# A change to a kernel

A Trainium2 kernel in raw Bass. Each change is traced through the code before it is run; then its result is given, and at the end why.

## The inputs

From the reference program:

~~~python
D_MODEL = 1024
BATCH = 1
SEQ = 1024
DEPTH = 1
POOL_WINDOWS = (2, 4, 8, 16)
POOL_GROUPS = len(POOL_WINDOWS)
POOL_WIDTH = D_MODEL
POOL_GROUP_DIM = POOL_WIDTH // POOL_GROUPS
SSM_EXPAND = 2
SSM_INNER = SSM_EXPAND * D_MODEL
SSM_HEAD_DIM = 64
SSM_HEADS = SSM_INNER // SSM_HEAD_DIM
SSM_GROUPS = 8
SSM_HEADS_PER_GROUP = SSM_HEADS // SSM_GROUPS
SSM_STATE = 128
SSM_CONV = 4
SSM_CHUNK = 128
SSM_CONV_DIM = SSM_INNER + 2 * SSM_GROUPS * SSM_STATE
SSM_NORM_GROUP = SSM_INNER // SSM_GROUPS
N_BRANCHES = 2
SPLITS = (
    POOL_WIDTH,
    POOL_WIDTH + SSM_INNER,
    POOL_WIDTH + SSM_INNER + SSM_CONV_DIM,
    POOL_WIDTH + SSM_INNER + SSM_CONV_DIM + SSM_HEADS,
    POOL_WIDTH + SSM_INNER + SSM_CONV_DIM + SSM_HEADS + D_MODEL,
)
IN_COLS = POOL_WIDTH + SSM_INNER + SSM_CONV_DIM + SSM_HEADS + N_BRANCHES * D_MODEL
PEER_HEADS = 8
PEER_KEYS = 128
PEER_EXPERTS = PEER_KEYS * PEER_KEYS
PEER_QUERY = 256
PEER_HALF = PEER_QUERY // 2
PEER_TOPK = 16
def setup_inputs(seed: int = 0) -> dict:
    key = jax.random.key(seed)
    ks = jax.random.split(key, 20)
    f32 = jnp.float32
    nrm = lambda k, shape, scale: jax.random.normal(k, shape, f32) * scale
    dt0 = jnp.exp(jax.random.uniform(ks[6], (DEPTH, SSM_HEADS), f32)
                  * (math.log(0.1) - math.log(0.001)) + math.log(0.001))
    return {
        "x": nrm(ks[0], (BATCH, SEQ, D_MODEL), 1.0),
        "w_in": nrm(ks[1], (DEPTH, D_MODEL, IN_COLS), D_MODEL ** -0.5),
        "pool_w": nrm(ks[2], (DEPTH, POOL_GROUPS, POOL_GROUP_DIM, POOL_GROUP_DIM), POOL_GROUP_DIM ** -0.5),
        "pool_scale": 1.0 + nrm(ks[3], (DEPTH, POOL_WIDTH), 0.02),
        "conv_w": nrm(ks[4], (DEPTH, SSM_CONV, SSM_CONV_DIM), SSM_CONV ** -0.5),
        "conv_b": nrm(ks[5], (DEPTH, SSM_CONV_DIM), 0.02),
        "dt_bias": dt0 + jnp.log(-jnp.expm1(-dt0)),
        "a_log": jnp.log(jax.random.uniform(ks[7], (DEPTH, SSM_HEADS), f32, 1.0, 16.0)),
        "d_skip": 1.0 + nrm(ks[8], (DEPTH, SSM_HEADS), 0.02),
        "ssm_norm_w": 1.0 + nrm(ks[9], (DEPTH, SSM_INNER), 0.02),
        "ssm_out": nrm(ks[10], (DEPTH, SSM_INNER, D_MODEL), SSM_INNER ** -0.5),
        "w_out": nrm(ks[11], (DEPTH, D_MODEL, D_MODEL), D_MODEL ** -0.5 * DN_BETA),
        "ln1_g": 1.0 + nrm(ks[12], (DEPTH, D_MODEL), 0.02),
        "ln1_b": nrm(ks[13], (DEPTH, D_MODEL), 0.02),
        "w_q": nrm(ks[14], (DEPTH, D_MODEL, PEER_HEADS * PEER_QUERY), D_MODEL ** -0.5),
        "sub_keys": nrm(ks[15], (DEPTH, 2, PEER_KEYS, PEER_HALF), PEER_HALF ** -0.5),
        "expert_u": nrm(ks[16], (DEPTH, PEER_EXPERTS, D_MODEL), D_MODEL ** -0.5),
        "expert_v": nrm(ks[17], (DEPTH, PEER_EXPERTS, D_MODEL), DN_BETA),
        "ln2_g": 1.0 + nrm(ks[18], (DEPTH, D_MODEL), 0.02),
        "ln2_b": nrm(ks[19], (DEPTH, D_MODEL), 0.02),
    }
def setup_inputs(seed=0):
    import zlib
    import numpy as np
    out = dict(_drawn_inputs(seed))
    spreads = {}
    factors = {'pool_scale': 3.237, 'd_skip': 3.517, 'ssm_norm_w': 2.791, 'ln2_g': 2.907, 'ln2_b': 2.842}
    for name, (base, spread) in spreads.items():
        noise = np.random.default_rng([zlib.crc32(name.encode()), seed]).standard_normal(out[name].shape)
        drawn = base * np.exp(spread * noise) if base else spread * noise
        out[name] = __import__('jax').numpy.asarray(drawn.astype(out[name].dtype))
    for name, factor in factors.items():
        out[name] = (out[name] * factor).astype(out[name].dtype)
    return out
~~~

## The kernel

This version passes the check below. Parts that the changes do not touch are left out, as marked.

~~~python
from contextlib import ExitStack
import concourse.bass as bass
from concourse import mybir
ALU = mybir.AluOpType
ACT = mybir.ActivationFunctionType
AX = mybir.AxisListType
F32 = mybir.dt.float32
U32 = mybir.dt.uint32
ds = bass.ds
P = 128
SEQ = 1024
D = 1024
KD = D // P
T = 256
NT = T // P
NC = SEQ // T
WINDOWS = (2, 4, 8, 16)
HALO = 16
INNER = 2 * D
HEADS = 32
HD = 64
GROUPS = 8
HG = HEADS // GROUPS
GW = HG * HD
TAPS = 4
PH = 8
KEYS = 128
TOPK = 16
UNITS = NT * PH
NCAND = sum(TOPK // (i + 1) for i in range(TOPK))
ALPHA = 2.0 ** 0.25
EPS = 1e-5
NEG = -1e30
LOWEST = -3.4028234663852886e38
RING = 4
AJ = 4
BA, BC, BW, BD = 8 * AJ, 12, 4, 8
BLOCKS = BA + BC + BW + BD
MA, MC, MW, MD = 12, 8, 4, 8
MAINS = AJ * MA + MC + MW + MD
TA, TW, TD = 12, 4, 8
TURNS = AJ * TA + TW + TD
PE_ROWS = (2, 5, 8, 11)
VPE = len(PE_ROWS)
DVE_ROWS = tuple(k for k in range(TOPK) if k not in PE_ROWS)
UROWS = TOPK + len(DVE_ROWS)
ROWS = 7
TURNS_OF_ROWS = UROWS // ROWS
def build(nc, x, xt, wblocks, wdt, poolw, pscale, convw, convb, dtb, alog, dskip, normw,
          ln1g, ln1b, ln2g, ln2b, subkt, eu, ev, out):
    with ExitStack() as ctx:
        def sb(name, shape, dt=F32):
            return ctx.enter_context(nc.sbuf_tensor(name, shape, dt))
        def pb(name):
            return ctx.enter_context(nc.psum_tensor(name, [P, 512], F32))
        def sem(name):
            return ctx.enter_context(nc.semaphore(name))
# ... lines 58 to 77 left out
        iota = sb("iota", [P, NCAND])
# ... lines 79 to 91 left out
        BT, CT = sb("BT", [P, 2, T]), sb("CT", [P, 2, T])
# ... lines 93 to 109 left out
        NTH = NT * HEADS
# ... lines 111 to 121 left out
        sel1 = late[:, 2048:2048 + TOPK * NCAND].rearrange("p (k n) -> p k n", k=TOPK)
        snext = late[:, 2848:2848 + KEYS]
        bm = late[:, 2976:2976 + 128].rearrange("p (u k) -> p u k", u=8)
        posf = late[:, 3104:3104 + 128].rearrange("p (u k) -> p u k", u=8)
# ... lines 126 to 133 left out
        candi = mflat[:, 912:912 + 8 * NCAND].rearrange("p (u n) -> p u n", u=8)
# ... lines 135 to 156 left out
        block_done = sem("block_done")
        xt_ready = sem("xt_ready")
# ... lines 159 to 184 left out
        BANKS = 2
        DECAYS = (7, 8, 10, 11)
        TURNED = 10
        CONV = (0, 1, 3, 4)
        STATE = 1
        NCONST = 10
        def spread(ap, n):
            s = list(ap.shape)
            return ap.unsqueeze(len(s)).to_broadcast(s + [n])
        def heads(table, t, j, gg):
            return table[:, ds(t * HEADS + j * 2 * HG + gg * HG, HG)]
        def weave(slots, front, per_slot=1, after=0):
            for n, _ in enumerate(slots):
                if n >= after:
                    for _ in range(per_slot):
                        next(front, None)
            for _ in front:
                pass
        def emptied(eng, c, m):
            eng.wait_ge(main_free, c * MAINS + m + BANKS)
        def unturned(eng, c, m):
            eng.wait_ge(turn_free, c * TURNS + m + BANKS)
        block = ctx.enter_context(nc.Block())
        @block.sync
        def _(sp):
            for dst_, src in ((wdt_s[:, :, :], wdt), (subk[:, :, :], subkt), (cw[:, :, :], convw),
                              (cbias[:, :], convb), (psc[:, :], pscale), (nw[:, :], normw),
                              (dtb_s[:, :], dtb.to_broadcast([P, HEADS])),
                              (a_s[:, :], alog.to_broadcast([P, HEADS])),
                              (dsk[:, :], dskip.to_broadcast([P, HEADS])),
                              (lng2[:, :], ln2g.to_broadcast([P, D]))):
                sp.dma_start(dst_, src).then_inc(const_dma, 16)
            def load_blocks(c, b):
                for r in range(RING):
                    sp.wait_ge(block_done, c * BLOCKS + b + r + 1)
                    sp.dma_start(ring[r][:, :, :], wblocks[ds(b + r, 1), :, :].rearrange("o p (k n) -> (o p) k n", k=KD)
                                 ).then_inc(w_ready[r], 16)
            def load_xt(c):
                sp.dma_start(xT[:, :, :], xt[:, :, ds(c * T, T)]).then_inc(xt_ready, 16)
            def superchunk(c):
                with sp.Fori(0, AJ) as j:
                    load_blocks(c, j * 8)
                    sp.wait_ge(turn_ready, c * TURNS + (j - 1) * TA + 3 + TURNED)
                    sp.dma_start(pw[:, :, :], poolw[ds(j, 1), :, :, :].rearrange("o p k n -> (o p) k n")
                                 ).then_inc(pw_ready, 16)
                    load_blocks(c, j * 8 + 4)
                with sp.Fori(0, 2) as m:
                    load_blocks(c, BA + m * 4)
                sp.wait_ge(turn_ready, c * TURNS + AJ * TA + TURNED)
                sp.dma_start(xres, x[ds(c * T, T), :].rearrange("(t p) d -> p t d", p=P)).then_inc(xres_ready, 16)
                sp.dma_start(lng1, ln1g.to_broadcast([P, D])).then_inc(xres_ready, 16)
                sp.dma_start(lnb1, ln1b.to_broadcast([P, D])).then_inc(xres_ready, 16)
                with sp.Fori(0, 4) as m:
                    load_blocks(c, BA + 8 + m * 4)
            load_xt(0)
            with sp.Fori(0, NC - 1) as c:
                superchunk(c)
                load_xt(c + 1)
            superchunk(NC - 1)
        @block.gpsimd
        def _(pool):
            pool.memset(ones[:, :], 1.0).then_inc(const_made, 1)
            pool.memset(mask[:, :], 0.0).then_inc(const_made, 1)
            pool.wait_ge(const_dma, 16 * NCONST)
            pool.memset(ident[:, :], 0.0).then_inc(const_made, 1)
            pool.wait_ge(const_made, 3)
            pool.affine_select(out=ident[:, :], in_=ident[:, :], compare_op=ALU.not_equal, fill=1.0, base=0,
                               pattern=[[1, P]], channel_multiplier=-1).then_inc(const_made, 1)
            pool.affine_select(out=upper[:, :], in_=ones[:, :], compare_op=ALU.is_ge, fill=0.0, base=0,
                               pattern=[[1, P]], channel_multiplier=-1).then_inc(const_made, 1)
            pool.affine_select(out=mask[:, :], in_=mask[:, :], compare_op=ALU.is_ge, fill=NEG, base=0,
                               pattern=[[1, P]], channel_multiplier=-1).then_inc(const_made, 1)
            pool.iota(iota[:, :], pattern=[[1, NCAND]], base=0, channel_multiplier=0,
                      allow_small_or_imprecise_dtypes=True).then_inc(const_made, 1)
            for w in range(4):
                pool.iota(pfix[:, w, :], pattern=[[1, 16]], base=1, channel_multiplier=0,
                          allow_small_or_imprecise_dtypes=True).then_inc(const_made, 1)
            by_dve, by_pe = pool.alloc_register("rows_by_dve"), pool.alloc_register("rows_by_pe")
            pool.reg_mov(by_dve, 1)
            pool.reg_mov(by_pe, 1)
            with pool.Fori(0, NC * UNITS // 2) as pair:
                for b in range(2):
                    n_dve = 0
                    for table in (eu, ev):
                        for k in range(TOPK):
                            if table is ev and k in PE_ROWS:
                                i = PE_ROWS.index(k)
                                count, used, dst_, landed = by_pe, row_free_pe, rows_pe[i], row_ready_pe[i]
                            else:
                                r = n_dve % ROWS
                                n_dve += 1
                                count, used, dst_, landed = by_dve, row_free, rows[r], row_ready[r]
                            n = pool.snap(count)
                            if table is eu and k == 0:
                                pool.wait_ge(idx_ready, pair * 2 + b + 1)
                            pool.wait_ge(used, n)
                            pool.reg_add(count, count, 1)
                            pool.indirect_dma_start(dst_[:, :], None, table,
                                                    bass.IndirectOffsetOnAxis(ap=icur[b][:, k:k + 1], axis=0)
                                                    ).then_inc(landed, 16)
        @block.tensor
        def _(pe):
            def block_in(c, turns, n):
                pe.wait_ge(w_ready[n % RING], (c * (BLOCKS // RING) + turns + n // RING + 1) * 16)
                return ring[n % RING]
            def bank(c, m, n):
                pe.wait_ge(main_free, c * MAINS + m + n + 1)
                return main[n % 2]
            def turn_bank(c, m, n):
                pe.wait_ge(turn_free, c * TURNS + m + n + 1)
                return turn[n % 2]
            def channels(dst_, w, src):
                for ct in range(2):
                    for k in range(KD):
                        last = pe.matmul(dst_[:, ct * T:(ct + 1) * T], w[:, k, ct * P:(ct + 1) * P], src[:, k, :],
                                         start=(k == 0), stop=(k == KD - 1))
                return last
            def tokens(dst_, w, src):
                for t in range(NT):
                    for k in range(KD):
                        last = pe.matmul(dst_[:, t * 256:(t + 1) * 256], src[:, k, t * P:(t + 1) * P], w[:, k, :],
                                         start=(k == 0), stop=(k == KD - 1))
                return last
            def dt_stage(c):
                pe.wait_ge(st_used, c * 4 * AJ + STATE)
                for t in range(NT):
                    for k in range(KD):
                        last = pe.matmul(stbank[:, 256 + t * HEADS:256 + (t + 1) * HEADS], xT[:, k, t * P:(t + 1) * P],
                                         wdt_s[:, k, :], start=(k == 0), stop=(k == KD - 1))
                last.then_inc(dt_proj, 1)
                pe.wait_ge(adt_ready, c + 1)
                pe.matmul(stbank[:, 320:320 + NTH], upper[:, :], adt[:, :], start=True, stop=True)
                pe.matmul(stbank[:, 384:384 + NTH], ones[:, :], adt[:, :], start=True, stop=True).then_inc(acum_ready, 1)
            def scan_scores(c, j, s):
                t, gg = s // 2, s % 2
                lbank = bank(c, j * MA, DECAYS[s])
                pe.matmul(lbank[:, :], ident[:, :], mask4, start=True, stop=False,
                          skip_group_check=True)
                for h in range(HG):
                    last = pe.matmul(lbank[:, h * P:(h + 1) * P],
                                     adtc[:, t, gg * HG + h:gg * HG + h + 1].to_broadcast([P, P]), upper[:, :],
                                     start=False, stop=(h == HG - 1), skip_group_check=True)
                last.then_inc(l_ready, 1)
            def scan_outputs(c, j, s):
# ... lines 329 to 341 left out
                pe.matmul(stbank[:, 0:GW], btok[:, t, gg * P:(gg + 1) * P], xdd[:, s % 2, :],
                          start=True, stop=True).then_inc(st_ready, 1)
            def convolve(c, j, n):
                pe.wait_ge(conv_raw, c * 4 * AJ + j * 4 + n + 1)
# ... lines 346 to 351 left out
            def open_sums(c, t):
                pe.wait_ge(vsum_read, c * NT + t + 1)
                for half in range(2):
                    pe.matmul(vbank[half][:, :], zeros[:, :], mask4,
                              start=True, stop=False, skip_group_check=True)
            def sums(c, u, b):
                for i in range(VPE):
                    pe.wait_ge(vdiag_ready, (c * UNITS + u) * VPE + i + 1)
                    pe.wait_ge(row_ready_pe[i], (c * UNITS + u + 1) * 16)
                    for half in range(2):
                        last = pe.matmul(vbank[half][:, :], vdiag[:, i, :], rows_pe[i][:, half * 512:(half + 1) * 512],
                                         start=False, stop=False, skip_group_check=True)
                    last.then_inc(row_free_pe, 1)
            def front_a1(c, j):
                for n in range(7):
                    w = block_in(c, j * (8 // RING), n)
                    dst_ = bank(c, j * MA, n)
                    (tokens if n == 6 else channels)(dst_, w, xT).then_inc(block_done, 1)
                    if n >= 3:
                        convolve(c, j, n - 3)
                    if n == 4:
                        pe.wait_ge(pw_ready, (c * AJ + j + 1) * 16)
                        pe.wait_ge(pool_done, c * AJ + j + 1)
                        dst_ = turn_bank(c, j * TA, 2)
                        for ct in range(2):
                            for k in range(2):
                                last = pe.matmul(dst_[:, ct * T:(ct + 1) * T], pw[:, k, ct * P:(ct + 1) * P],
                                                 pooled[:, k, :], start=(k == 0), stop=(k == 1))
                        last.then_inc(turn_ready, 1)
            def front_a2(c, j):
# ... lines 382 to 403 left out
                for s in range(4):
# ... lines 405 to 407 left out
                    if s == 0:
                        w = block_in(c, j * (8 // RING), 7)
                        tokens(bank(c, j * MA, 9), w, xT).then_inc(block_done, 1)
            def front_a3(c, j):
                pe.wait_ge(yn_ready, c * AJ + j + 1)
                for gg in range(2):
# ... lines 414 to 418 left out
                    last.then_inc(turn_ready, 1)
            def front_pair(c, q):
                if q == 0:
                    unturned(pe, c, AJ * TA)
                w = block_in(c, BA // RING, 3 * q)
                dst_ = bank(c, AJ * MA, 2 * q)
                channels(dst_, w, xT).then_inc(block_done, 1)
                lo, hi = block_in(c, BA // RING, 3 * q + 1), block_in(c, BA // RING, 3 * q + 2)
                dst_ = bank(c, AJ * MA, 2 * q + 1)
                for ct in range(2):
                    for k in range(2 * KD):
                        last = pe.matmul(dst_[:, ct * T:(ct + 1) * T], (lo, hi)[k // KD][:, k % KD, ct * P:(ct + 1) * P],
                                         yT[:, k, :], start=(k == 0), stop=(k == 2 * KD - 1))
                last.then_inc(block_done, 2)
            def front_w(c):
                pe.wait_ge(pair_merged, (c + 1) * 4)
                for n in range(4):
                    w = block_in(c, (BA + BC) // RING, n)
                    dst_ = bank(c, AJ * MA + MC, n)
                    tokens(dst_, w, merged).then_inc(block_done, 1)
                pe.wait_ge(h_ready, c + 1)
                for n in range(4):
                    dst_ = turn_bank(c, AJ * TA, n)
                    for ct in range(2):
                        for t in range(NT):
                            last = pe.transpose(dst_[:, ct * T + t * P:ct * T + (t + 1) * P],
                                                hf[:, t, (2 * n + ct) * P:(2 * n + ct + 1) * P], ident[:, :])
                    last.then_inc(turn_ready, 1)
            def front_d(c, i):
                def query(hh):
                    w = block_in(c, (BA + BC + BW) // RING + i, hh)
                    dst_ = bank(c, AJ * MA + MC + MW + i * 4, hh)
                    channels(dst_, w, hT).then_inc(block_done, 1)
                def score(hh):
                    emptied(pe, c, AJ * MA + MC + MW + i * 4 + hh + 1)
# ... lines 454 to 462 left out
                for hh in range(4):
                    if hh < 3:
                        query(hh + 1)
                    score(hh)
            pe.sem_inc(block_done, RING)
            pe.sem_inc(turn_ready, TURNED)
            pe.sem_inc(row_free_pe, VPE)
            pe.wait_ge(const_dma, 16 * NCONST)
            pe.wait_ge(const_made, 11)
            pe.wait_ge(dve_ready, 1)
            def superchunk(cf, cp):
                f, e = cf is not None, cp is not None
                if f:
                    pe.wait_ge(xt_ready, (cf + 1) * 16)
                    dt_stage(cf)
                if e:
                    open_sums(cp, 0)
                with pe.Fori(0, AJ) as j:
                    if f:
                        front_a1(cf, j)
                    if e:
                        sums(cp, j * 2, 0)
                    if f:
                        front_a2(cf, j)
                    if e:
                        sums(cp, j * 2 + 1, 1)
                    if f:
                        front_a3(cf, j)
                if e:
                    open_sums(cp, 1)
                for i in range(2):
                    if f:
                        front_pair(cf, 2 * i)
                        front_pair(cf, 2 * i + 1)
                    if e:
                        sums(cp, 8 + i, i)
                if f:
                    front_w(cf)
                if e:
                    sums(cp, 10, 0)
                    sums(cp, 11, 1)
                with pe.Fori(0, 2) as i:
                    if f:
                        front_d(cf, i)
                    if e:
                        for b in range(2):
                            sums(cp, 12 + i * 2 + b, b)
            superchunk(0, None)
            with pe.Fori(0, NC - 1) as c:
                superchunk(c + 1, c)
            superchunk(None, NC - 1)
        @block.scalar
        def _(act):
            def filled(c, blocks, m):
                act.wait_ge(block_done, c * BLOCKS + blocks + RING)
                return main[m % 2]
            def turned(c, m, n):
                act.wait_ge(turn_ready, c * TURNS + m + n + 1 + TURNED)
                return turn[n % 2]
# ... lines 522 to 528 left out
            def conv_weights(c, j, n):
                for ct in range(2):
                    for k in range(TAPS):
                        last = act.activation(cdiag[:, ct, k, :], ident[:, :], ACT.Copy,
                                              scale=cw[:, ds(j * 8 + n * 2 + ct, 1), k:k + 1].rearrange("p a b -> p (a b)"))
                last.then_inc(conv_raw, 1)
            def raw_conv(c, j, n):
# ... lines 536 to 540 left out
                act.copy(tail, craw[:, n % 2, :, T:T + 3])
            def front_dt(c):
                act.wait_ge(dt_abs, c + 1)
                act.activation(dte[:, :], dte[:, :], ACT.Exp).then_inc(dt_exp, 1)
                act.wait_ge(dt_u, c + 1)
                act.activation(dtl[:, :], dtu[:, :], ACT.Ln).then_inc(dt_ln, 1)
                act.wait_ge(dec_in, c + 1)
                act.activation(dst[:, :], dst[:, :], ACT.Exp)
                act.activation(eacum[:, :], stbank[:, 320:320 + NTH], ACT.Exp)
                act.activation(cdec[:, :], stbank[:, 384:384 + NTH], ACT.Exp).then_inc(dec_ready, 1)
            def front_a1(c, j):
                src = filled(c, j * 8 + 1, 0)[:, :].rearrange("p (a t) -> p a t", a=2)
                tail = ptail[:, ds(j * 2, 2), :]
                act.copy(praw[:, :, HALO:], src).then_inc(main_free, 1)
                act.copy(praw[:, :, 0:HALO], tail)
                act.drain()
                act.copy(tail, praw[:, :, T:T + HALO]).then_inc(pool_raw, 1)
                src = filled(c, j * 8 + 2, 1)[:, :].rearrange("p (a t) -> p a t", a=2)
                act.activation(gps, src, ACT.Sigmoid).then_inc(main_free, 1)
                raw_conv(c, j, 0)
                conv_weights(c, j, 0)
                raw_conv(c, j, 1)
                silu_conv(c, j, 0)
                conv_weights(c, j, 1)
            def silu_z(c, j, g):
                src = filled(c, j * 8 + 7 + g, 6 + 3 * g)[:, :].rearrange("p (t n) -> p t n", t=NT)
                act.activation(zs[:, :, g * GW:(g + 1) * GW], src, ACT.Silu).then_inc(main_free, 1)
# ... lines 568 to 598 left out
            def front_a3(c, j):
# ... lines 600 to 610 left out
                for gg in range(2):
# ... lines 612 to 616 left out
                    last.then_inc(turn_free, 1)
            def front_pair(c, q):
                if q >= 2:
                    act.wait_ge(pair_merged, c * 4 + q - 1)
                flat = lexp[:, q % 2, :, :].rearrange("p a b -> p (a b)")
                act.activation(flat, filled(c, BA + 3 * q + 1, 0)[:, :], ACT.Sigmoid).then_inc(main_free, 1)
                flat = mm[:, q % 2, :, :].rearrange("p a b -> p (a b)")
                act.copy(flat, filled(c, BA + 3 * q + 3, 1)[:, :]).then_inc(main_free, 1)
            def front_w(c):
                for n in range(4):
                    src = filled(c, BA + BC + n + 1, n)[:, :].rearrange("p (t n) -> p t n", t=NT)
                    act.copy(hf[:, :, n * 256:(n + 1) * 256], src).then_inc(main_free, 1)
                act.wait_ge(ln1_var, c + 1)
                act.activation(lstd[:, :], lstd[:, :], ACT.Sqrt).then_inc(ln1_std, 1)
                for n in range(4):
                    src = turned(c, AJ * TA, n)[:, :].rearrange("p (a t) -> p a t", a=2)
                    act.copy(hT[:, 2 * n:2 * n + 2, :], src).then_inc(turn_free, 1)
            def front_d(c, i, half):
                def query(hh):
                    src = filled(c, BA + BC + BW + i * 4 + hh + 1, hh)[:, :].rearrange("p (a t) -> p a t", a=2)
                    act.copy(qT[:, hh % 2, :, :], src).then_inc(main_free, 1)
                def score(hh):
                    src = turned(c, AJ * TA + TW + i * 4, hh)[:, :].rearrange("p (a n) -> p a n", a=4)
                    act.wait_ge(topk_done, c * PH + i * 4 + hh + 1)
                    act.copy(ssb[:, hh % 2, :, :], src).then_inc(turn_free, 1)
# ... lines 642 to 651 left out
                elif half == 3:
                    act.wait_ge(sm_in, c * 2 + i + 1)
                    act.activation(bex, bex, ACT.Exp).then_inc(sm_exp, 1)
            def gates(c, u, b):
                act.wait_ge(row_free, (c * UNITS + u) * UROWS + TOPK + ROWS)
                act.activation(hgel[:, b, :], hdot[:, b, :], ACT.Gelu).then_inc(gelu_ready, 1)
                act.wait_ge(hact_ready, c * UNITS + u + 1)
                act.wait_ge(row_free_pe, (c * UNITS + u) * VPE + VPE)
                for i, k in enumerate(PE_ROWS):
                    act.activation(vdiag[:, i, :], ident[:, :], ACT.Copy, scale=hact[:, b, k:k + 1]).then_inc(vdiag_ready, 1)
            def finish_tile(c, t):
                act.wait_ge(ln2_var, c * NT + t + 1)
                act.activation(pstd[:, :], pstd[:, :], ACT.Sqrt).then_inc(ln2_std, 1)
                act.wait_ge(out_ready, c * NT + t + 1)
                act.dma_start(out[ds(c * T + t * P, P), :], acc[:, :]).then_inc(out_done, 16)
            def superchunk(cf, cp):
                if cf is not None:
                    front_dt(cf)
                with act.Fori(0, AJ) as j:
                    if cf is not None:
                        front_a1(cf, j)
                    if cp is not None:
                        gates(cp, j * 2, 0)
                    if cf is not None:
                        front_a2(cf, j)
                    if cp is not None:
                        gates(cp, j * 2 + 1, 1)
                    if cf is not None:
                        front_a3(cf, j)
                if cp is not None:
                    finish_tile(cp, 0)
                for i in range(2):
                    if cf is not None:
                        front_pair(cf, 2 * i)
                    if cp is not None:
                        gates(cp, 8 + i, i)
                    if cf is not None:
                        front_pair(cf, 2 * i + 1)
                if cf is not None:
                    front_w(cf)
                if cp is not None:
                    for b in range(2):
                        gates(cp, 10 + b, b)
                with act.Fori(0, 2) as i:
                    for b in range(2):
                        if cf is not None:
                            front_d(cf, i, 2 * b)
                        if cp is not None:
                            gates(cp, 12 + i * 2 + b, b)
                        if cf is not None:
                            front_d(cf, i, 2 * b + 1)
                if cp is not None:
                    finish_tile(cp, 1)
            act.dma_start(lnb2[:, :], ln2b.to_broadcast([P, D])).then_inc(out_done, 16)
            act.sem_inc(main_free, BANKS)
            act.sem_inc(turn_free, BANKS)
            act.wait_ge(const_dma, 16 * NCONST)
            act.activation(a_s[:, :], a_s[:, :], ACT.Exp).then_inc(a_made, 1)
            act.wait_ge(dve_ready, 1)
            superchunk(0, None)
            with act.Fori(0, NC - 1) as c:
                superchunk(c + 1, c)
            superchunk(None, NC - 1)
            act.wait_ge(out_done, 16 * (NC * NT + 1))
        @block.vector
        def _(dve):
            def front_dt(c):
                dve.wait_ge(dt_proj, c + 1)
                dve.tensor_tensor(dtv[:, :].rearrange("p (t h) -> p t h", t=NT),
                                  stbank[:, 256:256 + NTH].rearrange("p (t h) -> p t h", t=NT),
                                  dtb_s[:, :].unsqueeze(1).to_broadcast([P, NT, HEADS]), ALU.add)
                dve.drain()
                dve.tensor_scalar(dtu[:, :], dtv[:, :], -1.0, None, ALU.mult)
                dve.drain()
                dve.tensor_tensor(dte[:, :], dtv[:, :], dtu[:, :], ALU.min).then_inc(dt_abs, 1)
                dve.wait_ge(dt_exp, c + 1)
                dve.tensor_scalar(dtu[:, :], dte[:, :], 1.0, None, ALU.add).then_inc(dt_u, 1)
                dve.drain()
                dve.tensor_scalar(dt_[:, :], dtu[:, :], -1.0, None, ALU.add)
                dve.reciprocal(adt[:, :], dtu[:, :])
                dve.drain()
                dve.tensor_tensor(dte[:, :], dte[:, :], dt_[:, :], ALU.subtract)
                dve.drain()
                dve.tensor_tensor(dte[:, :], dte[:, :], adt[:, :], ALU.mult)
                dve.drain()
                dve.wait_ge(dt_ln, c + 1)
                dve.tensor_tensor(dtl[:, :], dtl[:, :], dte[:, :], ALU.add)
                dve.drain()
                dve.scalar_tensor_tensor(out=dt_[:, :], in0=dtv[:, :], scalar=0.0, in1=dtl[:, :],
                                         op0=ALU.max, op1=ALU.add)
                dve.drain()
                dve.tensor_tensor(adt[:, :].rearrange("p (t h) -> p t h", t=NT),
                                  dt_[:, :].rearrange("p (t h) -> p t h", t=NT),
                                  a_s[:, :].unsqueeze(1).to_broadcast([P, NT, HEADS]), ALU.mult).then_inc(adt_ready, 1)
                dve.wait_ge(acum_ready, c + 1)
                dve.tensor_scalar(nacum[:, :], stbank[:, 320:320 + NTH], -1.0, None, ALU.mult)
                dve.drain()
                dve.tensor_tensor(dst[:, :], stbank[:, 384:384 + NTH], nacum[:, :], ALU.add).then_inc(dec_in, 1)
                dve.wait_ge(dec_ready, c + 1)
                dve.tensor_tensor(dst[:, :], dst[:, :], dt_[:, :], ALU.mult)
                dve.drain()
            def pooling(c, j, first):
                dve.wait_ge(pool_raw, c * AJ + j + 1)
                E = HALO + T
                src, dst_, reach = praw, psa, 1
                for w in range(4):
                    lo = 2 * reach - 1
                    dve.tensor_tensor(dst_[:, :, lo:E], src[:, :, lo:E], src[:, :, lo - reach:E - reach], ALU.add)
                    dve.drain()
                    fixed = dst_[:, :, HALO:E]
# ... lines 762 to 791 left out
            def scan_pre(c, j, s):
# ... lines 793 to 801 left out
                dve.tensor_tensor(mm[:, s % 2, :, :], lexp[:, s % 2, :, :],
                                  cbs[:, s, :].unsqueeze(1).to_broadcast([P, HG, P]), ALU.mult).then_inc(m_done, 1)
                yield
            def scan_post(c, j, s):
# ... lines 806 to 818 left out
                dve.drain()
                dve.tensor_tensor(yt1[:, :], yt1[:, :], ybank[:, 0:GW], ALU.add).then_inc(y_free, 1)
                dve.wait_ge(st_ready, n + 1)
                dve.tensor_tensor(st, st, stbank[:, 0:GW], ALU.add).then_inc(st_used, 1)
                yield
                dve.drain()
# ... lines 825 to 831 left out
            def rms_scale(c, j):
                dve.drain()
                dve.tensor_scalar(rms[:, :], rms[:, :], 1.0 / GW, EPS, ALU.mult, ALU.add).then_inc(rms_in, 1)
                yield
                dve.wait_ge(rms_sqrt, c * AJ + j + 1)
                dve.reciprocal(rmsr[:, :], rms[:, :]).then_inc(rms_rstd, 1)
                yield
            def scan(c, j):
# ... lines 840 to 845 left out
                yield from rms_scale(c, j)
            def front_pair(c, q):
                g = lexp[:, q % 2, :, :].rearrange("p a b -> p (a b)")
                m = mm[:, q % 2, :, :].rearrange("p a b -> p (a b)")
                dst_ = mflat[:, q * 512:(q + 1) * 512]
                emptied(dve, c, AJ * MA + 2 * q + 2)
                dve.tensor_tensor(m, m, g, ALU.mult)
                dve.drain()
                dve.tensor_tensor(dst_, dst_, m, ALU.add).then_inc(pair_merged, 1)
                yield
            def front_w(c):
                emptied(dve, c, AJ * MA + MC + MW)
                dve.wait_ge(xres_ready, (c + 1) * 48)
                for t in range(NT):
                    h = hf[:, t, :]
                    dve.scalar_tensor_tensor(out=h, in0=xres[:, t, :], scalar=ALPHA, in1=h, op0=ALU.mult, op1=ALU.add)
                    dve.drain()
                    yield
                    for a in range(2):
                        dve.bn_stats(stats[:, t, a, :], hf[:, t, a * 512:(a + 1) * 512])
                    dve.drain()
                    dve.bn_aggr(mv[:, t, :], stats[:, t, :, :])
                    yield
                dve.drain()
                dve.tensor_scalar(lstd[:, :], mv[:, :, 1], EPS, None, ALU.add).then_inc(ln1_var, 1)
                dve.wait_ge(ln1_std, c + 1)
                dve.reciprocal(lrst[:, :], lstd[:, :])
                for t in range(NT):
                    h = hf[:, t, :]
                    dve.drain()
                    dve.tensor_scalar(h, h, mv[:, t, 0:1], lrst[:, t:t + 1], ALU.subtract, ALU.mult)
                    dve.drain()
                    yield
                    dve.tensor_tensor(h, h, lng1, ALU.mult)
                    dve.drain()
                    yield
                    last = dve.tensor_tensor(h, h, lnb1, ALU.add)
                    yield
                last.then_inc(h_ready, 1)
                dve.drain()
# ... lines 886 to 902 left out
            def candidates():
# ... lines 904 to 933 left out
                    if u % 2:
                        yield
                dve.drain()
                dve.tensor_copy(posf, pos[:, :, :])
                dve.tensor_tensor(bex, bm, bm[:, :, 0:1].to_broadcast([P, 8, TOPK]), ALU.subtract).then_inc(sm_in, 1)
                dve.drain()
                yield
            def choose(c, i):
                for u in range(8):
                    dve.tensor_tensor(sel1, iota[:, :].unsqueeze(1).to_broadcast([P, TOPK, NCAND]),
                                      spread(posf[:, u, :], NCAND), ALU.is_equal)
                    dve.drain()
                    dve.tensor_tensor(sel1, sel1, candi[:, u, :].unsqueeze(1).to_broadcast([P, TOPK, NCAND]), ALU.mult)
                    dve.drain()
                    yield
                    dve.tensor_reduce(self_[:, u, :], sel1, AX.X, ALU.add)
                    dve.drain()
                    yield
                dve.wait_ge(sm_exp, c * 2 + i + 1)
                dve.tensor_reduce(bsum, bex, AX.X, ALU.add)
                dve.drain()
                dve.reciprocal(bsum, bsum)
                dve.drain()
                for t in range(NT):
                    to = ds(t * PH + i * 4, 4)
                    dve.tensor_copy(idxf[:, to, :], self_[:, t:8:2, :])
                    dve.tensor_tensor(gatef[:, to, :], bex[:, t:8:2, :],
                                      spread(bsum.rearrange("p (h t) -> p h t", t=NT)[:, :, t], TOPK), ALU.mult)
                dve.drain()
                yield
# ... lines 964 to 971 left out
            def take_over():
                dve.tensor_copy(idxp[:, 0:UNITS, :], idxf[:, :, :])
                dve.tensor_copy(gatep[:, :, :], gatef[:, :, :])
                dve.tensor_copy(hp[:, :, :], hf[:, :, :])
                dve.drain()
            def next_indices(u, b):
                dve.tensor_copy(icur[b][:, :].unsqueeze(1), idxp[:, ds(u, 1), :]).then_inc(idx_ready, 1)
            def dots(c, t, u, b):
                for k in range(TOPK):
                    dve.wait_ge(row_ready[k % ROWS], ((c * UNITS + u) * TURNS_OF_ROWS + k // ROWS + 1) * 16)
                    r = rows[k % ROWS][:, :]
                    last = dve.tensor_tensor_reduce(r, r, hp[:, t, :], 1.0, 0.0, ALU.mult, ALU.add, hdot[:, b, k:k + 1])
                    last.then_inc(row_free, 1)
                    yield
            def sums(c, u, b):
                dve.wait_ge(gelu_ready, c * UNITS + u + 1)
                dve.tensor_tensor(hact[:, b:b + 1, :], hgel[:, b:b + 1, :], gatep[:, ds(u, 1), :], ALU.mult).then_inc(hact_ready, 1)
                for n, k in enumerate(DVE_ROWS, start=TOPK):
                    dve.drain()
                    if k == DVE_ROWS[-1]:
                        for i in range(VPE):
                            dve.wait_ge(row_ready_pe[i], (c * UNITS + u + 1) * 16)
                    dve.wait_ge(row_ready[n % ROWS], ((c * UNITS + u) * TURNS_OF_ROWS + n // ROWS + 1) * 16)
                    dve.scalar_tensor_tensor(out=acc[:, :], in0=rows[n % ROWS][:, :], scalar=hact[:, b, k:k + 1],
                                             in1=acc[:, :], op0=ALU.mult, op1=ALU.add).then_inc(row_free, 1)
                    yield
            def start_tile(c, t):
                dve.wait_ge(out_done, (c * NT + t + 1) * 16)
                dve.tensor_scalar(acc[:, :], hp[:, t, :], ALPHA, None, ALU.mult)
            def finish_tile(c, t):
# ... lines 1002 to 1012 left out
                dve.drain()
                dve.tensor_scalar(pstd[:, :], pmv[:, 1:2], EPS, None, ALU.add).then_inc(ln2_var, 1)
                dve.wait_ge(ln2_std, c * NT + t + 1)
                dve.reciprocal(prst[:, :], pstd[:, :])
# ... lines 1017 to 1019 left out
                dve.tensor_tensor(acc[:, :], acc[:, :], lng2[:, :], ALU.mult)
                dve.drain()
                dve.tensor_tensor(acc[:, :], acc[:, :], lnb2[:, :], ALU.add).then_inc(out_ready, 1)
            def none():
                return iter(())
            def superchunk(cf, cp, first=False):
                f, e = cf is not None, cp is not None
                if e:
                    take_over()
                if f:
                    front_dt(cf)
                if e:
                    start_tile(cp, 0)
                with dve.Fori(0, AJ) as j:
                    for b in range(2):
                        if e:
                            next_indices(j * 2 + b + 1, 1 - b)
                        weave(dots(cp, 0, j * 2 + b, b) if e else none(), pooling(cf, j, first) if f and b == 0 else none(), after=8)
                        weave(sums(cp, j * 2 + b, b) if e else none(),
                              (scan if b else merge_pool)(cf, j) if f else none(), 2 if b else 1, after=0 if b else 2)
                if e:
                    finish_tile(cp, 0)
                for i in range(2):
                    if e:
                        next_indices(9 + i, 1 - i)
                    weave(dots(cp, 1, 8 + i, i) if e else none(), front_pair(cf, 2 * i) if f else none())
                    if e and i == 0:
                        start_tile(cp, 1)
                    weave(sums(cp, 8 + i, i) if e else none(), front_pair(cf, 2 * i + 1) if f else none())
                if e:
                    next_indices(11, 1)
                weave(dots(cp, 1, 10, 0) if e else none(), front_w(cf) if f else none())
                if e:
                    weave(sums(cp, 10, 0), none())
                    next_indices(12, 0)
                    weave(dots(cp, 1, 11, 1), none())
                    weave(sums(cp, 11, 1), none())
                with dve.Fori(0, 2) as i:
                    if e:
                        dve.tensor_copy(idxp[:, UNITS, :], idxf[:, 0, :])
                        dve.drain()
                    for b in range(2):
                        if e:
                            next_indices(13 + i * 2 + b, 1 - b)
                        weave(dots(cp, 1, 12 + i * 2 + b, b) if e else none(), front_d(cf, i, 2 * b) if f else none())
                        weave(sums(cp, 12 + i * 2 + b, b) if e else none(), front_d(cf, i, 2 * b + 1) if f else none())
                if e:
                    finish_tile(cp, 1)
# ... lines 1068 to 1084 left out
            dve.drain()
            dve.reciprocal(pfix[:, :, :], pfix[:, :, :])
            dve.drain()
            for w in range(4):
                dve.tensor_scalar(pfix[:, w, :], pfix[:, w, :], float(WINDOWS[w]), None, ALU.mult)
            dve.wait_ge(const_dma, 16 * NCONST)
            dve.wait_ge(a_made, 1)
            dve.tensor_scalar(a_s[:, :], a_s[:, :], -1.0, None, ALU.mult).then_inc(dve_ready, 1)
            dve.drain()
            superchunk(0, None, first=True)
            dve.tensor_copy(icur[0][:, :], idxf[:, 0, :]).then_inc(idx_ready, 1)
            with dve.Fori(0, NC - 1) as c:
                superchunk(c + 1, c)
            superchunk(None, NC - 1)
_OUT = (1, SEQ, D)
def kernel(**inputs):
    import numpy as np
    import concourse.bacc as bacc
    from concourse.bass_utils import run_bass_kernel_spmd
    a = {k: np.asarray(v) for k, v in inputs.items()}
# ... lines 1105 to 1107 left out
    def blk(w, col):
        return w[:, col:col + 256].reshape(KD, P, 256).transpose(1, 0, 2).reshape(P, KD * 256)
# ... lines 1110 to 1119 left out
    def by_block(v):
        v = v.reshape(-1, 4096)
        cols = []
        for j in range(AJ):
            for c0 in (512 * j, 512 * j + 256, INNER + 256 * j, INNER + D + 256 * j):
                cols += [v[:, c0:c0 + P], v[:, c0 + P:c0 + 2 * P]]
        return np.stack(cols, 0).transpose(2, 0, 1)
# ... lines 1127 to 1144 left out
    args = [nc.dram_tensor(k, v.shape, mybir.dt.from_np(v.dtype), kind="ExternalInput").ap() for k, v in arrays.items()]
    args.append(nc.dram_tensor("h_out", (SEQ, D), F32, kind="ExternalOutput").ap())
# ... lines 1147 to 1150 left out
~~~

## The check

Each version is built for the chip and then run in the instruction-level simulator with its race detector on. The run must end, and the outputs must be finite and agree with the reference within bounds. A version can fail by a data race, a semaphore race, a deadlock, NaN or inf, wrong values, a read of memory that it has not written, or a refusal by the build. The simulator fills memory that was never written with NaN and refuses most reads of bytes that still belong to an earlier tile.

## Change 1, to the kernel above

~~~diff
--- before.py
+++ after.py
@@ -193,13 +193,14 @@
             return ap.unsqueeze(len(s)).to_broadcast(s + [n])
         def heads(table, t, j, gg):
             return table[:, ds(t * HEADS + j * 2 * HG + gg * HG, HG)]
-        def weave(slots, front, per_slot=1, after=0):
+        def weave(slots, front, per_slot=1, after=0, rest=True):
             for n, _ in enumerate(slots):
                 if n >= after:
                     for _ in range(per_slot):
                         next(front, None)
-            for _ in front:
-                pass
+            if rest:
+                for _ in front:
+                    pass
         def emptied(eng, c, m):
             eng.wait_ge(main_free, c * MAINS + m + BANKS)
         def unturned(eng, c, m):
@@ -234,13 +235,20 @@
                 sp.dma_start(xres, x[ds(c * T, T), :].rearrange("(t p) d -> p t d", p=P)).then_inc(xres_ready, 16)
                 sp.dma_start(lng1, ln1g.to_broadcast([P, D])).then_inc(xres_ready, 16)
                 sp.dma_start(lnb1, ln1b.to_broadcast([P, D])).then_inc(xres_ready, 16)
-                with sp.Fori(0, 4) as m:
+                with sp.Fori(0, 2) as m:
                     load_blocks(c, BA + 8 + m * 4)
+                sp.wait_ge(block_done, c * BLOCKS + BA + BC + RING)
+            def rest(c):
+                with sp.Fori(0, 2) as m:
+                    load_blocks(c, BA + 16 + m * 4)
             load_xt(0)
             with sp.Fori(0, NC - 1) as c:
                 superchunk(c)
                 load_xt(c + 1)
+                rest(c)
             superchunk(NC - 1)
+            load_xt(NC - 1)
+            rest(NC - 1)
         @block.gpsimd
         def _(pool):
             pool.memset(ones[:, :], 1.0).then_inc(const_made, 1)
@@ -305,13 +313,15 @@
                         last = pe.matmul(dst_[:, t * 256:(t + 1) * 256], src[:, k, t * P:(t + 1) * P], w[:, k, :],
                                          start=(k == 0), stop=(k == KD - 1))
                 return last
-            def dt_stage(c):
+            def dt_product(c):
+                pe.wait_ge(xt_ready, (c + 1) * 16)
                 pe.wait_ge(st_used, c * 4 * AJ + STATE)
                 for t in range(NT):
                     for k in range(KD):
                         last = pe.matmul(stbank[:, 256 + t * HEADS:256 + (t + 1) * HEADS], xT[:, k, t * P:(t + 1) * P],
                                          wdt_s[:, k, :], start=(k == 0), stop=(k == KD - 1))
                 last.then_inc(dt_proj, 1)
+            def dt_sums(c):
                 pe.wait_ge(adt_ready, c + 1)
                 pe.matmul(stbank[:, 320:320 + NTH], upper[:, :], adt[:, :], start=True, stop=True)
                 pe.matmul(stbank[:, 384:384 + NTH], ones[:, :], adt[:, :], start=True, stop=True).then_inc(acum_ready, 1)
@@ -472,9 +482,6 @@
             pe.wait_ge(dve_ready, 1)
             def superchunk(cf, cp):
                 f, e = cf is not None, cp is not None
-                if f:
-                    pe.wait_ge(xt_ready, (cf + 1) * 16)
-                    dt_stage(cf)
                 if e:
                     open_sums(cp, 0)
                 with pe.Fori(0, AJ) as j:
@@ -498,8 +505,12 @@
                         sums(cp, 8 + i, i)
                 if f:
                     front_w(cf)
+                    dt_product(cf + 1)
                 if e:
                     sums(cp, 10, 0)
+                if f:
+                    dt_sums(cf + 1)
+                if e:
                     sums(cp, 11, 1)
                 with pe.Fori(0, 2) as i:
                     if f:
@@ -507,6 +518,8 @@
                     if e:
                         for b in range(2):
                             sums(cp, 12 + i * 2 + b, b)
+            dt_product(0)
+            dt_sums(0)
             superchunk(0, None)
             with pe.Fori(0, NC - 1) as c:
                 superchunk(c + 1, c)
@@ -665,8 +678,6 @@
                 act.wait_ge(out_ready, c * NT + t + 1)
                 act.dma_start(out[ds(c * T + t * P, P), :], acc[:, :]).then_inc(out_done, 16)
             def superchunk(cf, cp):
-                if cf is not None:
-                    front_dt(cf)
                 with act.Fori(0, AJ) as j:
                     if cf is not None:
                         front_a1(cf, j)
@@ -690,8 +701,11 @@
                 if cf is not None:
                     front_w(cf)
                 if cp is not None:
-                    for b in range(2):
-                        gates(cp, 10 + b, b)
+                    gates(cp, 10, 0)
+                if cf is not None:
+                    front_dt(cf + 1)
+                if cp is not None:
+                    gates(cp, 11, 1)
                 with act.Fori(0, 2) as i:
                     for b in range(2):
                         if cf is not None:
@@ -708,6 +722,7 @@
             act.wait_ge(const_dma, 16 * NCONST)
             act.activation(a_s[:, :], a_s[:, :], ACT.Exp).then_inc(a_made, 1)
             act.wait_ge(dve_ready, 1)
+            front_dt(0)
             superchunk(0, None)
             with act.Fori(0, NC - 1) as c:
                 superchunk(c + 1, c)
@@ -724,6 +739,7 @@
                 dve.tensor_scalar(dtu[:, :], dtv[:, :], -1.0, None, ALU.mult)
                 dve.drain()
                 dve.tensor_tensor(dte[:, :], dtv[:, :], dtu[:, :], ALU.min).then_inc(dt_abs, 1)
+                yield
                 dve.wait_ge(dt_exp, c + 1)
                 dve.tensor_scalar(dtu[:, :], dte[:, :], 1.0, None, ALU.add).then_inc(dt_u, 1)
                 dve.drain()
@@ -734,6 +750,7 @@
                 dve.drain()
                 dve.tensor_tensor(dte[:, :], dte[:, :], adt[:, :], ALU.mult)
                 dve.drain()
+                yield
                 dve.wait_ge(dt_ln, c + 1)
                 dve.tensor_tensor(dtl[:, :], dtl[:, :], dte[:, :], ALU.add)
                 dve.drain()
@@ -743,10 +760,12 @@
                 dve.tensor_tensor(adt[:, :].rearrange("p (t h) -> p t h", t=NT),
                                   dt_[:, :].rearrange("p (t h) -> p t h", t=NT),
                                   a_s[:, :].unsqueeze(1).to_broadcast([P, NT, HEADS]), ALU.mult).then_inc(adt_ready, 1)
+                yield
                 dve.wait_ge(acum_ready, c + 1)
                 dve.tensor_scalar(nacum[:, :], stbank[:, 320:320 + NTH], -1.0, None, ALU.mult)
                 dve.drain()
                 dve.tensor_tensor(dst[:, :], stbank[:, 384:384 + NTH], nacum[:, :], ALU.add).then_inc(dec_in, 1)
+                yield
                 dve.wait_ge(dec_ready, c + 1)
                 dve.tensor_tensor(dst[:, :], dst[:, :], dt_[:, :], ALU.mult)
                 dve.drain()
@@ -940,13 +959,12 @@
                 yield
             def choose(c, i):
                 for u in range(8):
-                    dve.tensor_tensor(sel1, iota[:, :].unsqueeze(1).to_broadcast([P, TOPK, NCAND]),
-                                      spread(posf[:, u, :], NCAND), ALU.is_equal)
-                    dve.drain()
-                    dve.tensor_tensor(sel1, sel1, candi[:, u, :].unsqueeze(1).to_broadcast([P, TOPK, NCAND]), ALU.mult)
-                    dve.drain()
-                    yield
-                    dve.tensor_reduce(self_[:, u, :], sel1, AX.X, ALU.add)
+                    for k in range(TOPK):
+                        dve.scalar_tensor_tensor(out=sel1[:, k, :], in0=iota[:, :], scalar=posf[:, u, k:k + 1],
+                                                 in1=candi[:, u, :], op0=ALU.is_equal, op1=ALU.mult,
+                                                 accum_out=self_[:, u, k:k + 1])
+                        if k == 7:
+                            yield
                     dve.drain()
                     yield
                 dve.wait_ge(sm_exp, c * 2 + i + 1)
@@ -1026,8 +1044,6 @@
                 f, e = cf is not None, cp is not None
                 if e:
                     take_over()
-                if f:
-                    front_dt(cf)
                 if e:
                     start_tile(cp, 0)
                 with dve.Fori(0, AJ) as j:
@@ -1042,18 +1058,19 @@
                 for i in range(2):
                     if e:
                         next_indices(9 + i, 1 - i)
-                    weave(dots(cp, 1, 8 + i, i) if e else none(), front_pair(cf, 2 * i) if f else none())
+                    weave(dots(cp, 1, 8 + i, i) if e else none(), front_pair(cf, 2 * i) if f else none(), after=14)
                     if e and i == 0:
                         start_tile(cp, 1)
-                    weave(sums(cp, 8 + i, i) if e else none(), front_pair(cf, 2 * i + 1) if f else none())
+                    weave(sums(cp, 8 + i, i) if e else none(), front_pair(cf, 2 * i + 1) if f else none(), after=10)
                 if e:
                     next_indices(11, 1)
-                weave(dots(cp, 1, 10, 0) if e else none(), front_w(cf) if f else none())
+                w = front_w(cf) if f else none()
+                weave(dots(cp, 1, 10, 0) if e else none(), w, after=12, rest=False)
+                weave(sums(cp, 10, 0) if e else none(), w, 2)
                 if e:
-                    weave(sums(cp, 10, 0), none())
                     next_indices(12, 0)
-                    weave(dots(cp, 1, 11, 1), none())
-                    weave(sums(cp, 11, 1), none())
+                weave(dots(cp, 1, 11, 1) if e else none(), front_dt(cf + 1) if f else none(), after=1)
+                weave(sums(cp, 11, 1) if e else none(), none())
                 with dve.Fori(0, 2) as i:
                     if e:
                         dve.tensor_copy(idxp[:, UNITS, :], idxf[:, 0, :])
@@ -1091,6 +1108,8 @@
             dve.wait_ge(a_made, 1)
             dve.tensor_scalar(a_s[:, :], a_s[:, :], -1.0, None, ALU.mult).then_inc(dve_ready, 1)
             dve.drain()
+            for _ in front_dt(0):
+                pass
             superchunk(0, None, first=True)
             dve.tensor_copy(icur[0][:, :], idxf[:, 0, :]).then_inc(idx_ready, 1)
             with dve.Fori(0, NC - 1) as c:
~~~

### Trace

1. The hunks, in order.
- `weave` gains `rest=True`; with False the front generator is left unfinished.
- sync: the last four `load_blocks` groups split in two; `wait_ge(block_done, c*BLOCKS+BA+BC+RING)`, then `load_xt(c+1)`, then `rest(c)`. After the last superchunk, `load_xt(NC-1)` again.
- tensor: `dt_stage` becomes `dt_product` and `dt_sums`, moved after `front_w` of the previous chunk; touches `xT`, `stbank`, `adt`, `dt_proj`, `acum_ready`, `st_used`.
- scalar: `front_dt(cf+1)` moves between gates 10 and 11.
- vector: `front_dt` becomes a generator, woven into `dots(cp,1,11,1)`; `choose` uses `scalar_tensor_tensor` with `accum_out`; pair and `front_w` weaves get `after`, and `front_w` is split over dots and sums.

2. Sync blocks. BLOCKS = 32+12+4+8 = 56. The old loop covered BA+8 plus m*4, m=0..3: blocks 40, 44, 48, 52. New: 40, 44, then BA+16 = 48, 52. The count is the same. `load_blocks(c,40)` carries blocks 40..43 (last pair), 44 carries 44..47 (w). `rest` carries 48..55 (queries).

3. When may `xT` be overwritten? The wait is `block_done >= c*56+44+4`. `pe.sem_inc(block_done, RING)` seeds 4, so this is 44 blocks consumed: BA 32 and BC 12. `xT` readers are front_a1, front_a2 (`tokens(bank(c, j*MA, 9), w, xT)`), the first `channels` of front_pair, and the dt product. All four pairs end at block 44: each pair increments 1+2 = 3, 12 in all. `front_w` tokens read `merged`, query reads `hT`. dt_product(c) precedes chunk c. So the xT write is ordered after its readers by PE increments, which complete in order on PE.

4. Does the sync queue stall in a cycle? The wait at 44 done needs blocks up to 43 loaded, which precede it. load_xt(c+1) is then issued, then rest(c) first waits for 48+r+1 = 49..52, meaning 45..48 consumed: w blocks, consumed in front_w, before dt_product. PE dt_product(cf+1) waits `xt_ready >= (cf+2)*16`; load_xt(cf+1) was issued earlier than rest. xt_ready increments: load_xt(0), then c+1 for c=0..2, then one more: 5 in total = 80. dt_product(cf+1) with cf=3 waits 5*16 = 80. It is met by the extra load.

5. Semaphore race on `xt_ready`: can two loads be in flight? load_xt(1) follows a wait on block_done in chunk 0, which PE reached after waiting xt_ready 16. Only one is in flight at a time.

6. PE loop shape: `superchunk(0,None)`, then Fori c over 0..2 with `superchunk(c+1,c)`, then `superchunk(None,3)`. dt for indices: prologue 0, then 1, then c+2 = 2,3,4. dt 4 runs with reloaded chunk 3 data: finite. Scalar and vector do the same: front_dt(0), front_dt(1), then cf+1 = 2..4. All three sides agree. The final superchunk has f False and runs none.

7. `st_used` wait: `c*4*AJ+STATE` = c*16+1. For c=0 it needs 1, presumably the vector initialisation in lines 1068 to 1084, left out. It was required before too, and PE awaited `dve_ready` first. For c+1: (c+1)*16+1, all scans of chunk c done; scan increments `st_used` once per s, 4 per j, 16 per chunk. The scans finish in the vector's j loop, before front_pair. No dependence on later vector work.

8. stbank bank use: PE writes columns 256..447 of the bank. Vector `st` reads of 0:GW precede (st_used). dt_sums waits adt_ready, after vector read dt_proj columns. Scalar reads 320.. and 384.. after `dec_in`, which follows the vector's stbank reads. Next PE write to stbank is in scan_outputs, next chunk; does it wait for scalar's exp? Previously too dec_ready was followed by vector work, and the scan waits on vector-produced data (xdd etc., from dst). Vector's last step waits `dec_ready` before later work; scan_outputs reads `xdd`, which vector makes after. That holds.

9. Are front_dt's tables still read by chunk cf when overwritten for cf+1? `dt_`, `adt`, `nacum`, `dst`, `eacum`, `cdec` are read by scans of chunk cf. The scans end in the j loop. PE's `adtc` (broadcast of adt columns) is read in scan_scores, finished before `l_ready`, which the scan consumes. Scalar's read of `nacum` (exp bias) sits in front_a3, ahead of scan completion. The vector writes nacum after acum_ready. All those readers are upstream of `st_used` or in the scalar's own order: the vector's dt_abs is preceded by dt_proj, PE in order after front_a3; adt write: PE scan_scores done. Scalar's exp(dte) comes after front_w in its own queue, and `dt_exp` gates the rest. The dtv write occurs earlier, but dtv is vector-only in the printed lines.

10. Do those tables share memory with `late`, `mflat` or `lexp`/`mm`? Their declarations are in left-out lines (93 to 109, 111 to 121, 126 to 133). `dt_`, `adt` take names `[:, :]`, suggesting own tensors. Views such as `xres`, `lng1`, `sel1`, `posf` are written without `[:, :]`. `dtv[:, :]` and `dst[:, :]` are sliced like tensors.

11. Deadlock in the middle superchunk. Vector order: dots 10 woven after 12 with front_w, sums 10 with the rest of w, next_indices(12,0), dots 11 with front_dt, sums 11. PE order: front_w, dt_product, sums 10, dt_sums, sums 11. Scalar order: front_w, gates 10, front_dt, gates 11.
- front_w yields: 2 per t = 4, then 3 per t = 6, 10 total. dots: 16 slots, n=12..15 gives 4 nexts, so steps to the last yield of t=1 stats. sums: 12 slots, 2 per slot. The first statement of `sums` waits `gelu_ready` for unit 10, before any of the w remainder (ln1_var).
- Scalar: front_w waits `ln1_var` before gates 10. Gelu for unit 10 is issued in gates, after scalar front_w. `ln1_var` is incremented after `yield` number 4, on the fifth next.
The question is whether vector reaches ln1_var before gelu_ready.

12. Counting exactly: nexts at n=12, 13, 14, 15 produce the four yields (t=0: after scalar_tensor_tensor, after bn_aggr; t=1 the same). The fifth next would run `lstd`/`ln1_var`. With `rest=False` there is no drain loop. So the first weave ends suspended after t=1's bn_aggr. The second `weave(sums(cp,10,0), w, 2)` first calls next on the slots: `dve.wait_ge(gelu_ready, c*UNITS+10+1)` is emitted before any next(front).
- Vector waits for gelu_ready of unit 10.
- Scalar `front_w`: four copies, then `act.wait_ge(ln1_var, c+1)`, emitted before `gates(cp,10,0)`, whose Gelu increments gelu_ready.
- `ln1_var` is produced only by the vector in front_w, after that wait.

13. Can anything else satisfy either wait? gelu_ready counts one per gates: units 0..9 of chunk cp give cp*16+10; the wait needs cp*16+11. No earlier surplus exists, as only `gates` increments it. ln1_var with c=cf needs cf+1; front_w of chunks 0..cf-1 gave cf. In the first mixed superchunk cf=1, cp=0: ln1_var stands at 1, 2 needed; gelu_ready at 10, 11 needed. Each waits on the other. The generator's body of `dots` has a yield after each of 16 rows, `for n, _ in enumerate(slots)`, so n=15 is the last; four nexts confirmed. The old code ran `front_w` to its end inside the dots weave, hence no cycle before.

14. Recheck of the seam: front_w's `yield` count before ln1_var. In `for t in range(NT)`, yields: after the residual and after bn_aggr, NT=2, four in total. Then `dve.drain()` and `tensor_scalar(...).then_inc(ln1_var, 1)` run only on next number five. The cycle stands.

15. Remaining places. `choose`: in0 `iota` [P, NCAND], scalar posf [P,1], in1 candi, all SBUF; is_equal then mult with add accumulation selects one candidate; the Trainium skill does not say what the accumulate default is in this form. The front_pair weave with after=14: dots 16 slots and sums 12 slots, one yield, and rest drains; scalar's front_pair(2i) precedes gates(8+i), while front_pair(2i+1) follows it: vector's 2i+1 runs inside sums, after gelu. That agrees. front_dt in dots 11: scalar reaches front_dt after gates 10, whose hact_ready comes at the start of sums 10; no cycle there.

16. Weighing: the vector stops at gelu_ready for unit 10 of chunk 0 while scalar stops at ln1_var for chunk 1, in the first mixed superchunk, on every schedule. Nothing earlier in the printed lines fails. The forecast is a deadlock.

Verdict before the run: it deadlocks (chance of passing: 4 in 100).

### Result

The version deadlocked.

~~~text
DeadlockException: Deadlock detected!
simulate(): machine quiescent with 7 timeline(s) still parked — deadlock:
  Core 0: DVE waits for ACT, ACT waits for DVE.
  The program has branches, so an instruction said to be still to come may never run.
  Core 0: DVE is stuck at I-6867 (TensorTensor, kernel.py:1006): gelu_ready (Sem162) is 10 and must be >= 11. ACT I-4336 (Activation, kernel.py:670) adds 1 on each pass of its loop, and ACT is stuck in that loop at I-4913; 15 more instructions would add to it.
  Core 0: ACT is stuck at I-4913 (Activation, kernel.py:643): ln1_var (Sem139) is 1 and must be >= 2. DVE I-6872 (TensorScalarPtr, kernel.py:889) would add 1, but comes 4 instructions after I-6867, where DVE is stuck.
  Core 0: PL is stuck at I-830 (RegisterAlu, just before kernel.py:290): row_free (Sem157) is 303 and must be >= 304. DVE I-9018 (ISA, kernel.py:1001) adds 1 on each pass of its loop, and DVE is stuck in that loop at I-6867; 447 more instructions would add to it.
  Core 0: PE is stuck at I-2864 (RegisterAlu, just before kernel.py:454): h_ready (Sem141) is 1 and must be >= 2. DVE I-6892 (TensorTensor, kernel.py:901) would add 1, but comes 21 instructions after I-6867, where DVE is stuck.
  Core 0: SP is stuck at I-8598 (FusedRegOps, just before kernel.py:221): block_done (Sem108) is 108 and must be >= 109. PE I-2001 (Matmult, kernel.py:307) adds 1 on each pass of its loop, and PE is stuck in that loop at I-2864; 23 more instructions would add to it.
~~~

## Trying a fix

Steps 12 and 13 found this: DVE's gelu_ready 10 against 11 and ACT's ln1_var 1 against 2. PE's h_ready wait also holds the transposes that ACT's front_w needs. A fifth `next` therefore cannot suffice; moving ACT's gate 10 before ln1_var keeps the split of front_w.

~~~diff
--- before.py
+++ after.py
@@ -636,8 +636,10 @@
                 flat = mm[:, q % 2, :, :].rearrange("p a b -> p (a b)")
                 act.copy(flat, filled(c, BA + 3 * q + 3, 1)[:, :]).then_inc(main_free, 1)
-            def front_w(c):
+            def front_w(c, cp):
                 for n in range(4):
                     src = filled(c, BA + BC + n + 1, n)[:, :].rearrange("p (t n) -> p t n", t=NT)
                     act.copy(hf[:, :, n * 256:(n + 1) * 256], src).then_inc(main_free, 1)
+                if cp is not None:
+                    gates(cp, 10, 0)
                 act.wait_ge(ln1_var, c + 1)
                 act.activation(lstd[:, :], lstd[:, :], ACT.Sqrt).then_inc(ln1_std, 1)
@@ -700,6 +702,6 @@
                         front_pair(cf, 2 * i + 1)
                 if cf is not None:
-                    front_w(cf)
-                if cp is not None:
+                    front_w(cf, cp)
+                elif cp is not None:
                     gates(cp, 10, 0)
                 if cf is not None:
~~~

ACT now gives gelu_ready its eleventh count before it waits for ln1_var, and its row_free_pe wait of 44 is met by four seeds and ten units. DVE can finish front_w inside sums 10, releasing h_ready and the transposes. Each gate still runs once. The risks are the unseen memory layout behind the earlier front_dt, and the accumulator output in choose, which the deadlock may have hidden. A pass is more likely than not. Chance of passing: 75 in 100.

The patched version passed the check.

The run confirms that the patched version passes this check, simulated, not run on a chip. The patch cures the fault: the Gelu no longer stands behind `ln1_var`. It keeps the split of vector `front_w`, under which `ln1_var`, and so scalar's Sqrt and `hT` copies, must follow that Gelu in any case where both chunks are present; the patch puts them behind the rest of gate 10 as well. Calling `gates(cp, 10, 0)` after scalar `front_w` and dropping `rest=False` would mend it elsewhere, giving up that split.

## Why change 1 failed

The deciding rule is in the code: a wait on an engine holds every later instruction of that engine, so two engines whose waits each precede the increment that the other needs cannot go on. Before change 1, `weave` ran vector `front_w` to its end before `sums(cp, 10, 0)` emitted its wait, which protected these lines. A chip would hang too: the Trainium skill's page on hangs names unsatisfiable semaphore waits as a cause.

The trace in hindsight. The forecast of a deadlock was right; steps 11 to 13 decided it.

Step 2 is slightly off: "carries blocks 40..43 (last pair)". The last pair is blocks 41 to 43; block 40 is the third block of pair q = 2. Nothing depended on it.

Steps 7 to 10 leaned on left-out lines (the first increment of `st_used`, `scan_outputs`, `front_a3`, the table declarations). The patched version keeps the placement of `front_dt` and the new `choose`, and it passed, so within the check those doubts are settled, as is step 15's doubt about the accumulate.

To carry over. When a generator is left unfinished and resumed in a later weave, count its yields to see which increments move behind the next block's waits, then compare with the other engine's order of the same wait and increment.
